# A change to a kernel

A Trainium2 kernel in Tile for eight cores. Each change is traced through the code before it is run; then its result is given, and at the end why.

## The inputs

From the reference program:

~~~python
D_MODEL = 2048
BATCH = 1
SEQ = 256
DEPTH = 2
N_MIXERS = 2
N_SSM_LAYERS = (DEPTH + 1) // 2
N_ATTN_LAYERS = DEPTH // 2
SSM_EXPAND = 2
D_INNER = SSM_EXPAND * D_MODEL
SSM_HEAD_DIM = 64
SSM_HEADS = D_INNER // SSM_HEAD_DIM
SSM_GROUPS = 8
SSM_STATE = 128
CONV_WIDTH = 4
CHUNK = 128
CONV_DIM = D_INNER + 2 * SSM_GROUPS * SSM_STATE
IN_PROJ_DIM = D_INNER + CONV_DIM + SSM_HEADS
ATTN_GROUPS = ((128, 1), (512, 4), (2048, 16))
N_ATTN_GROUPS = len(ATTN_GROUPS)
HEADS_PER_GROUP = 16
ATTN_HEAD_DIM = 64
ATTN_WIDTH = HEADS_PER_GROUP * ATTN_HEAD_DIM
QKV_DIM = 3 * N_ATTN_GROUPS * ATTN_WIDTH
D_FF = 4 * D_MODEL
EPS = 1e-5
kernel_name = "hybrid_ssd_dilated_alibi_trunk"
_drawn_inputs = setup_float32
def setup_float32(seed: int = 0) -> dict:
    key = jax.random.key(0)
    ks = jax.random.split(key, 20)
    f32 = jnp.float32
    nS, nA, L = N_SSM_LAYERS, N_ATTN_LAYERS, DEPTH
    def normal(k, shape, scale):
        return jax.random.normal(k, shape, f32) * scale
    x = jax.random.normal(ks[0], (BATCH, SEQ, D_MODEL), f32)
    norm_mix = 1.0 + normal(ks[1], (L, D_MODEL), 0.02)
    norm_mlp = 1.0 + normal(ks[2], (L, D_MODEL), 0.02)
    ssm_w_in = normal(ks[3], (nS, D_MODEL, IN_PROJ_DIM), D_MODEL ** -0.5)
    ssm_conv_w = normal(ks[4], (nS, CONV_WIDTH, CONV_DIM), CONV_WIDTH ** -0.5)
    ssm_conv_b = normal(ks[5], (nS, CONV_DIM), 0.02)
    dt0 = jnp.exp(jax.random.uniform(ks[6], (nS, SSM_HEADS), f32,
                                     math.log(1e-3), math.log(1e-1)))
    ssm_dt_bias = dt0 + jnp.log(-jnp.expm1(-dt0))
    ssm_a_log = jnp.log(jax.random.uniform(ks[7], (nS, SSM_HEADS), f32, 1.0, 16.0))
    ssm_d = 1.0 + normal(ks[8], (nS, SSM_HEADS), 0.02)
    ssm_norm_w = 1.0 + normal(ks[9], (nS, D_INNER), 0.02)
    ssm_w_out = normal(ks[10], (nS, D_INNER, D_MODEL), D_INNER ** -0.5)
    attn_w_qkv = normal(ks[11], (nA, D_MODEL, QKV_DIM), D_MODEL ** -0.5)
    attn_w_o = normal(ks[12], (nA, ATTN_WIDTH, D_MODEL), ATTN_WIDTH ** -0.5)
    mlp_w1 = normal(ks[13], (L, D_MODEL, D_FF), D_MODEL ** -0.5)
    mlp_w2 = normal(ks[14], (L, D_FF, D_MODEL), D_FF ** -0.5)
    final_norm = 1.0 + normal(ks[15], (D_MODEL,), 0.02)
    return {"x": x, "norm_mix": norm_mix, "norm_mlp": norm_mlp,
            "ssm_w_in": ssm_w_in, "ssm_conv_w": ssm_conv_w, "ssm_conv_b": ssm_conv_b,
            "ssm_dt_bias": ssm_dt_bias, "ssm_a_log": ssm_a_log, "ssm_d": ssm_d,
            "ssm_norm_w": ssm_norm_w, "ssm_w_out": ssm_w_out,
            "attn_w_qkv": attn_w_qkv, "attn_w_o": attn_w_o,
            "mlp_w1": mlp_w1, "mlp_w2": mlp_w2, "final_norm": final_norm}
def setup_float32(seed=0):
    import zlib
    import numpy as np
    out = dict(_drawn_inputs(seed))
    spreads = {}
    factors = {'norm_mlp': 2.763, 'ssm_d': 5.63, 'ssm_norm_w': 3.545, 'final_norm': 2.749}
    for name, (base, spread) in spreads.items():
        noise = np.random.default_rng([zlib.crc32(name.encode()), seed]).standard_normal(out[name].shape)
        drawn = base * np.exp(spread * noise) if base else spread * noise
        out[name] = __import__('jax').numpy.asarray(drawn.astype(out[name].dtype))
    for name, factor in factors.items():
        out[name] = (out[name] * factor).astype(out[name].dtype)
    return out
def setup_inputs():
    return {k: jnp.asarray(v).astype(jnp.bfloat16) for k, v in setup_float32(0).items()}
~~~

## The kernel

This version passes the check below.

~~~python
import numpy as np
import ml_dtypes
from concourse import mybir, bass
BF = mybir.dt.bfloat16
F32 = mybir.dt.float32
I32 = mybir.dt.int32
ACT = mybir.ActivationFunctionType
ALU = mybir.AluOpType
AX = mybir.AxisListType
CORES = ("core_a", "core_b", "hbm")
EPS = 1e-5
NEG = -1e30
DEPTH = 3
def input_shard_spec():
    return {
        "ssm_w_out": (None, CORES, None),
        "attn_w_o": (None, CORES, None),
        "mlp_w1": (None, None, CORES),
        "mlp_w2": (None, CORES, None),
    }
def _consts():
    i = np.arange(128)
    ident = np.eye(128)
    uincl = (i[:, None] <= i[None, :]).astype(np.float64)
    lstrict = (i[:, None] > i[None, :]).astype(np.float64)
    mean = np.full((128, 128), 1.0 / 2048)
    sel = (i[:, None] % 16 == np.arange(16)[None, :]).astype(np.float64)
    main = np.concatenate([ident, uincl, lstrict, mean, sel], 1)
    j = np.arange(256)
    dist = 128 + i[:, None] - j[None, :]
    masks = []
    for win, dil in ((128, 1), (512, 4), (2048, 16)):
        ok = (dist >= 0) & (dist <= win) & (dist % dil == 0)
        masks.append(np.where(ok, 0.0, NEG))
    negdist = np.where(dist >= 0, -dist, 0)
    attn = np.concatenate([negdist] + masks, 1)
    expand = np.zeros((8, 512))
    for c in range(512):
        expand[c // 64, c] = 1
    n = 48
    sl = np.exp2(-8.0 * np.arange(1, n + 1) / n).reshape(3, 16)
    slopes = np.stack([np.concatenate([sl[:, 2 * c], sl[:, 2 * c + 1]]) for c in range(8)])
    b = lambda a: np.ascontiguousarray(a.astype(ml_dtypes.bfloat16))
    return b(main), b(attn), b(expand), np.ascontiguousarray(slopes.astype(np.float32))
def kernel(tc, ins, outs):
    nc = tc.nc
    PS = bass.MemoryType.PSUM
    c_main, c_attn, c_exp, c_slope = _consts()
    d_main = nc.inline_tensor(c_main, name="cmain")
    d_attn = nc.inline_tensor(c_attn, name="cattn")
    d_exp = nc.inline_tensor(c_exp, name="cexp")
    d_slope = nc.inline_tensor(c_slope, name="cslope")
    from contextlib import ExitStack
    with ExitStack() as es:
        P = es.enter_context(tc.tile_pool(name="p", bufs=1))
        W = es.enter_context(tc.tile_pool(name="w", bufs=1))
        T = es.enter_context(tc.tile_pool(name="t", bufs=2))
        ACC = es.enter_context(tc.tile_pool(name="acc", bufs=6, space=PS))
        SM = es.enter_context(tc.tile_pool(name="sm", bufs=2, space=PS))
        es.enter_context(nc.allow_low_precision("bf16 kernel"))
        ET = mybir.EngineType
        es.enter_context(tc.manual_schedule(engines={ET.PE, ET.Activation, ET.DVE, ET.SP}))
        def acc(shape, dt=F32, nm="acc"):
            return ACC.tile(shape, dt, name=nm, tag="acc")
        def sm(shape, dt=F32, nm="sm"):
            return SM.tile(shape, dt, name=nm, tag="sm")
        xf = []
        for h in range(2):
            t = W.tile([128, 2048], BF, name=f"xf{h}", tag=f"w2_3_{h}")
            xf.append(t)
        aq = nc.scalar
        rows = lambda ap: ap.rearrange("(m p) -> m p", p=128)
        vn = P.tile([128, 128], BF, name="vn")
        vec = P.tile([128, 128], BF, name="vec")
        nc.vector.memset(vn[:], 0.0)
        nc.vector.memset(vec[:], 0.0)
        epst = P.tile([128, 1], F32, name="epst")
        nc.vector.memset(epst[:], EPS)
        warm = P.tile([128, 1], F32, name="warm")
        nc.scalar.activation(warm[:], epst[:], ACT.Sqrt)
        pidg = nc.gpsimd.partition_id()
        nc.sync.dma_start(out=xf[0][:], in_=ins["x"][0, 0:128, :])
        aq.dma_start(out=vn[0:32, :], in_=ins["norm_mix"].rearrange("l (m p) -> (l m) p", p=128))
        cm = P.tile([128, 528], BF, name="cm")
        nc.sync.dma_start(out=cm[:], in_=d_main[:, :])
        ident, uincl, lstrict, meanm, sel = (cm[:, 0:128], cm[:, 128:256], cm[:, 256:384], cm[:, 384:512], cm[:, 512:528])
        aq.dma_start(out=vn[32:64, :], in_=ins["norm_mlp"].rearrange("l (m p) -> (l m) p", p=128))
        aq.dma_start(out=vn[64:80, :], in_=rows(ins["final_norm"][:]))
        expd = P.tile([8, 512], BF, name="expd")
        aq.dma_start(out=expd[:], in_=d_exp[:, :])
        nc.sync.dma_start(out=xf[1][:], in_=ins["x"][0, 128:256, :])
        pid = nc.sync.partition_id()
        hv = P.tile([128, 16], BF, name="hv")
        nc.gpsimd.dma_start(out=hv[:, 0:8], in_=ins["ssm_dt_bias"][0:1, bass.ds(pidg * 8, 8)].broadcast_to([128, 8]))
        nc.gpsimd.dma_start(out=hv[:, 8:16], in_=ins["ssm_a_log"][0:1, bass.ds(pidg * 8, 8)].broadcast_to([128, 8]))
        cw, cb_ = ins["ssm_conv_w"], ins["ssm_conv_b"]
        nc.gpsimd.dma_start(out=vec[0:16, :], in_=cw[0, :, bass.ds(pidg * 512, 512)].rearrange("t (m p) -> t m p", p=128))
        cwb = cw[0].rearrange("t (a c) -> t a c", c=1024)
        nc.gpsimd.dma_start(out=vec[16:24, :], in_=cwb[:, 4:6, bass.ds(pidg * 128, 128)])
        nc.gpsimd.dma_start(out=vec[24:28, :], in_=rows(cb_[0, bass.ds(pidg * 512, 512)]))
        nc.gpsimd.dma_start(out=vec[28:30, :], in_=cb_[0].rearrange("(a c) -> a c", c=1024)[4:6, bass.ds(pidg * 128, 128)])
        nc.gpsimd.dma_start(out=vec[30:34, :], in_=rows(ins["ssm_norm_w"][0, bass.ds(pidg * 512, 512)]))
        dsk = P.tile([8, 1], BF, name="dsk")
        nc.gpsimd.dma_start(out=dsk[:], in_=ins["ssm_d"][0, bass.ds(pidg * 8, 8)].rearrange("(p o) -> p o", o=1))
        win = ins["ssm_w_in"]
        chain = []
        gate = []
        def wload(out, in_):
            d = nc.sync.dma_start(out=out, in_=in_)
            while gate:
                tc.add_manual_dep(d.ins, gate.pop().ins.name,
                                  mybir.DependencyInfo(mybir.DependencyClass.Sync, mybir.DependencyReason.DATA), reason="after exchange")
            if len(chain) >= DEPTH:
                tc.add_manual_dep(d.ins, chain[-DEPTH].ins.name,
                                  mybir.DependencyInfo(mybir.DependencyClass.Sync, mybir.DependencyReason.DATA), reason="queue depth")
            chain.append(d)
        def wtile(tag, shape):
            return W.tile(shape, BF, name=tag, tag=tag)
        def kview(ap):
            return ap.rearrange("(k p) c -> p k c", p=128)
        wx = []
        for q in range(4):
            t = wtile(f"s{q}", [128, 4, 512])
            wload(out=t[:], in_=kview(win[0, q * 512:(q + 1) * 512, bass.ds(pid * 512 + 4096, 512)]))
            wx.append(t)
        wdt = wtile("wdt", [128, 16, 8])
        wload(out=wdt[:], in_=kview(win[0, :, bass.ds(pid * 8 + 10240, 8)]))
        wbc = []
        for b in range(2):
            t = wtile(f"bc{b}", [128, 16, 128])
            wload(out=t[:], in_=kview(win[0, :, bass.ds(pid * 128 + 8192 + b * 1024, 128)]))
            wbc.append(t)
        xo = W.tile([32, 2048], BF, name="xo", tag="w2_2_1")
        nc.sync.dma_start(out=xo[:], in_=ins["x"][0].rearrange("(h t) f -> h t f", h=2)[:, bass.ds(pid * 16, 16), :])
        wz = []
        for q in range(4):
            t = wtile(f"s{4 + q}", [128, 4, 512])
            wload(out=t[:], in_=kview(win[0, q * 512:(q + 1) * 512, bass.ds(pid * 512, 512)]))
            wz.append(t)
        wout = []
        for n in range(4):
            t = wtile(f"wo{n}", [128, 4, 512])
            wload(out=t[:], in_=kview(ins["ssm_w_out"][0, :, n * 512:(n + 1) * 512]))
            wout.append(t)
        def load_mlp(l, w1, w2):
            for fh in range(2):
                for q in range(4):
                    t = wtile(f"w1_{fh}_{q}", [128, 4, 512])
                    w1[fh][q] = t
                    wload(out=t[:], in_=kview(ins["mlp_w1"][l, q * 512:(q + 1) * 512, fh * 512:(fh + 1) * 512]))
                    yield 1
            for n in range(4):
                for q in range(2):
                    t = wtile(f"w2_{n}_{q}", [128, 4, 512])
                    w2[n][q] = t
                    wload(out=t[:], in_=kview(ins["mlp_w2"][l, q * 512:(q + 1) * 512, n * 512:(n + 1) * 512]))
                    yield 1
        rsb = [P.tile([128, 2048], BF, name=f"rsb{h}") for h in range(2)]
        agb = [P.tile([128, 8, 256], BF, name=f"agb{h}") for h in range(2)]
        shared = [t[:] for t in rsb + agb]
        cc = es.enter_context(tc.collective(replica_groups=[list(range(8))], shared_outs=shared, sems=16))
        sems = list(cc.sems)
        def do_ag(h, src):
            s = sems.pop(0)
            inc = cc.remote_dma_broadcast_einops(agb[h][:], src[:], remote_sem=s, repeat="R p f -> S p R f")
            cc.wait_inc(s, inc, acquire=[agb[h][:]])
        def do_rs(h, src):
            s = sems.pop(0)
            inc = cc.remote_dma_broadcast_einops(rsb[h][:], src[:], remote_sem=s, rearrange="R (S a) f -> S (R a) f")
            cc.wait_inc(s, inc, acquire=[rsb[h][:]])
        def rsqrt(out, ms, scale, n, tg):
            v = T.tile([128, n], F32, name="rv", tag="rv" + tg)
            nc.scalar.activation(v[:], ms, ACT.Sqrt, scale=scale, bias=epst[:])
            nc.vector.reciprocal(out, v[:])
        dgx = []
        def xin(h):
            jk = T.tile([128, 2048], BF, name="jk", tag="y4", bufs=2)
            ss = T.tile([128, 2], F32, name="ss")
            nc.scalar.activation(jk[:, 0:1024], xf[h][:, 0:1024], ACT.Square, accum_out=ss[:, 0:1])
            nc.vector.scalar_tensor_tensor(jk[:, 1024:2048], xf[h][:, 1024:2048], 1.0, xf[h][:, 1024:2048],
                                           op0=ALU.mult, op1=ALU.mult, accum_out=ss[:, 1:2])
            st = T.tile([128, 1], F32, name="st")
            nc.vector.tensor_tensor(st[:], ss[:, 0:1], ss[:, 1:2], op=ALU.add)
            r0 = T.tile([128, 1], F32, name="r0")
            rsqrt(r0[:], st[:], 1.0 / 2048, 1, f"x{h}")
            d = T.tile([128, 128], BF, name="dgx")
            nc.vector.tensor_scalar(d[:], ident, r0[:], None, op0=ALU.mult)
            dgx.append(d)
        def xtrans(h):
            for i in range(4):
                pt = acc([128, 4, 128], nm="pt")
                for k in range(4):
                    nc.tensor.matmul(pt[:, k], lhsT=xf[h][:, (i * 4 + k) * 128:(i * 4 + k + 1) * 128], rhs=dgx[h][:], start=True, stop=True)
                if i % 2 == 0:
                    nc.vector.tensor_tensor(agb[h][:].rearrange("p r (k t) -> p k r t", t=16)[:, i * 4:i * 4 + 4],
                                            pt[:].rearrange("p k (r t) -> p k r t", t=16),
                                            vt[:, i * 4:i * 4 + 4].unsqueeze(2).unsqueeze(3).broadcast_to([128, 4, 8, 16]), op=ALU.mult)
                else:
                    for k in range(4):
                        c = i * 4 + k
                        nc.scalar.activation(agb[h][:, :, c * 16:(c + 1) * 16], pt[:, k].rearrange("p (r t) -> p r t", t=16),
                                             ACT.Copy, scale=vt[:, c:c + 1])
        xin(0)
        vt = P.tile([128, 128], F32, name="vt")
        pv = sm([128, 80], F32, "pv")
        nc.tensor.matmul(pv[:], lhsT=vn[:], rhs=cm[:, 0:80], start=True, stop=True)
        nc.vector.tensor_copy(vt[:, 0:80], pv[:])
        xtrans(0)
        xin(1)
        id8 = P.tile([8, 8], F32, name="id8")
        nc.vector.tensor_copy(id8[:], cm[0:8, 0:8])
        xT = P.tile([128, 2, 16, 16], F32, name="xT")
        def xown():
            px = acc([128, 16, 32], nm="px")
            for m in range(16):
                nc.tensor.matmul(px[:, m, :], lhsT=xo[:, m * 128:(m + 1) * 128], rhs=cm[0:32, 0:32], start=True, stop=True)
            for h in range(2):
                nc.vector.tensor_copy(xT[:, h], px[:, :, h * 16:(h + 1) * 16])
        NS = [None, None]
        LAST = [None, None]
        def norm1(h, g0):
            sq = T.tile([128, 16, 16], BF, name="sq", tag=f"sq{h}", bufs=1)
            nc.scalar.activation(sq[:], xT[:, h], ACT.Square)
            gx = T.tile([128, 16, 16], F32, name="gx", tag=f"gx{h}", bufs=1)
            nc.vector.tensor_tensor(gx[:], xT[:, h], vt[:, g0:g0 + 16].unsqueeze(2).broadcast_to([128, 16, 16]), op=ALU.mult)
            NS[h] = sq, gx
        def norm2(h):
            sq, gx = NS[h]
            pst = sm([128, 16], F32, "pst")
            for m in range(16):
                nc.tensor.matmul(pst[:], lhsT=meanm, rhs=sq[:, m, :], start=m == 0, stop=m == 15)
            r = T.tile([128, 16], F32, name="r", tag=f"r{h}")
            rsqrt(r[:], pst[:], 1.0, 16, f"n{h}")
            hm = T.tile([128, 256], BF, name="hm", tag=f"hm{h}", bufs=1)
            LAST[0] = nc.vector.tensor_tensor(hm[:].rearrange("p (m t) -> p m t", m=16), gx[:], r[:].unsqueeze(1).broadcast_to([128, 16, 16]), op=ALU.mult)
            return hm
        def hk(h, k):
            return agb[h][:, :, k * 16:(k + 1) * 16]
        ngA = P.tile([128, 8], F32, name="ngA")
        dch = P.tile([128, 4], F32, name="dch")
        dgD = P.tile([128, 4, 128], BF, name="dgD")
        dgW = wtile("dgb", [128, 24, 128])
        def prep():
            pv2 = sm([128, 34], F32, "pv2")
            nc.tensor.matmul(pv2[:], lhsT=vec[:], rhs=cm[:, 0:34], start=True, stop=True)
            nc.vector.tensor_copy(vt[:, 80:114], pv2[:])
            nc.scalar.activation(ngA[:], hv[:, 8:16], ACT.Exp)
            nc.vector.tensor_scalar(ngA[:], ngA[:], -1.0, None, op0=ALU.mult)
            pd = sm([128, 4], F32, "pd")
            for m in range(4):
                nc.tensor.matmul(pd[:, m:m + 1], lhsT=expd[:, m * 128:(m + 1) * 128], rhs=dsk[:], start=True, stop=True)
            nc.vector.tensor_copy(dch[:], pd[:])
            for t in range(4):
                for m in range(6):
                    c = 80 + 4 * t + m if m < 4 else 96 + 2 * t + m - 4
                    nc.vector.tensor_scalar(dgW[:, t * 6 + m], ident, vt[:, c:c + 1], None, op0=ALU.mult)
            for m in range(4):
                nc.vector.tensor_scalar(dgD[:, m], ident, dch[:, m:m + 1], None, op0=ALU.mult)
        uT = P.tile([128, 6, 260], BF, name="uT")
        nc.vector.memset(uT[:, :, 0:4], 0.0)
        state = P.tile([128, 512], BF, name="state")
        def b3(ap, n, m):
            return ap.unsqueeze(2).broadcast_to([128, n, m])
        R = [{}, {}]
        def dt1(h):
            r = R[h]
            pdq = sm([8, 128], F32, "pdq")
            for k in range(16):
                nc.tensor.matmul(pdq[:], lhsT=wdt[:, k, :], rhs=hk(h, k), start=k == 0, stop=k == 15)
            r["dq"] = T.tile([8, 128], F32, name="dq")
            nc.vector.tensor_copy(r["dq"][:], pdq[:])
        def dt2(h):
            r = R[h]
            pdt = sm([128, 8], F32, "pdt")
            nc.tensor.matmul(pdt[:], lhsT=r["dq"][:], rhs=id8[:], start=True, stop=True)
            d0 = T.tile([128, 8], F32, name="d0")
            nc.vector.tensor_tensor(d0[:], pdt[:], hv[:, 0:8], op=ALU.add)
            dt = r["dt"] = T.tile([128, 8], F32, name="dt")
            nc.scalar.activation(dt[:], d0[:], ACT.Softplus)
            a = T.tile([128, 8], F32, name="a")
            nc.vector.tensor_tensor(a[:], dt[:], ngA[:], op=ALU.mult)
            ah = r["ah"] = T.tile([128, 8], BF, name="ah")
            nc.vector.tensor_copy(ah[:], a[:])
            al = r["al"] = T.tile([128, 8], BF, name="al")
            nc.vector.tensor_tensor(al[:], a[:], ah[:], op=ALU.subtract)
        def dt3(h):
            r = R[h]
            ah, al = r["ah"], r["al"]
            pc = sm([128, 16], F32, "pc")
            nc.tensor.matmul(pc[:, 0:8], lhsT=uincl, rhs=ah[:], start=True, stop=False, skip_group_check=True)
            nc.tensor.matmul(pc[:, 0:8], lhsT=uincl, rhs=al[:], start=False, stop=True, skip_group_check=True)
            nc.tensor.matmul(pc[:, 8:16], lhsT=lstrict, rhs=ah[:], start=False, stop=False, skip_group_check=True)
            nc.tensor.matmul(pc[:, 8:16], lhsT=lstrict, rhs=al[:], start=False, stop=True, skip_group_check=True)
            ec = r["ec"] = T.tile([128, 16], F32, name="ec")
            nc.scalar.activation(ec[:], pc[:], ACT.Exp)
            aU = r["aU"] = T.tile([128, 2, 8, 128], BF, name="aU", tag="y4", bufs=2)
            ub = uincl.unsqueeze(1).broadcast_to([128, 8, 128])
            nc.vector.tensor_tensor(aU[:, 0], ub, b3(ah[:], 8, 128), op=ALU.mult)
            nc.vector.tensor_tensor(aU[:, 1], ub, b3(al[:], 8, 128), op=ALU.mult)
        def dt4(h):
            r = R[h]
            LT = r["LT"] = T.tile([128, 8, 128], BF, name="LT", tag="b2", bufs=5)
            for g in range(2):
                pl = acc([128, 4, 128], nm="pl")
                for v in range(2):
                    nc.tensor.matmul(pl[:], lhsT=lstrict, rhs=r["aU"][:, v, g * 4:(g + 1) * 4, :], start=v == 0, stop=v == 1)
                nc.scalar.activation(LT[:, g * 4:(g + 1) * 4], pl[:], ACT.Exp)
        def s1x(h):
            o = 4 + h * 128
            pxx = acc([128, 4, 128], nm="pxx")
            for k in range(16):
                for m in range(4):
                    nc.tensor.matmul(pxx[:, m], lhsT=wx[k // 4][:, k % 4, m * 128:(m + 1) * 128], rhs=hk(h, k),
                                     start=(k == 0 and m == 0), stop=k == 15, skip_group_check=True)
                    yield 1
            nc.scalar.activation(uT[:, 0:4, o:o + 128], pxx[:], ACT.Copy)
        def s1bc(h):
            o = 4 + h * 128
            pbc = acc([128, 2, 128], nm="pbc")
            for b in range(2):
                for k in range(16):
                    nc.tensor.matmul(pbc[:, b], lhsT=wbc[b][:, k, :], rhs=hk(h, k),
                                     start=(k == 0 and b == 0), stop=k == 15, skip_group_check=True)
                    yield 1
            nc.vector.tensor_copy(uT[:, 4:6, o:o + 128], pbc[:])
        def s1z(h):
            r = R[h]
            pz = acc([128, 4, 128], nm="pz")
            for k in range(16):
                for m in range(4):
                    nc.tensor.matmul(pz[:, m], lhsT=wz[k // 4][:, k % 4, m * 128:(m + 1) * 128], rhs=hk(h, k),
                                     start=(k == 0 and m == 0), stop=k == 15, skip_group_check=True)
                    yield 1
            zs = r["zs"] = T.tile([128, 4, 128], BF, name="zs", tag="b1", bufs=6)
            nc.scalar.activation(zs[:], pz[:], ACT.Silu)
        def conv(h):
            o = 4 + h * 128
            xs = R[h]["xs"] = T.tile([128, 6, 128], BF, name="xs")
            for g, ms in enumerate(((4, 5), (0, 1, 2, 3))):
                pcv = acc([128, 4, 128], nm="pcv")
                for i, m in enumerate(ms):
                    for t in range(4):
                        nc.tensor.matmul(pcv[:, i], lhsT=dgW[:, t * 6 + m, :], rhs=uT[:, m, o - 3 + t:o + 125 + t],
                                         start=t == 0, stop=t == 3)
                for i, m in enumerate(ms):
                    nc.scalar.activation(xs[:, m], pcv[:, i], ACT.Silu, bias=vt[:, 104 + m:105 + m])
        def ssd1(h):
            r = R[h]
            xs, dt, LT = r["xs"], r["dt"], r["LT"]
            pcb = sm([128, 128], F32, "pcb")
            nc.tensor.matmul(pcb[:], lhsT=xs[:, 4], rhs=xs[:, 5], start=True, stop=True)
            cbm = T.tile([128, 128], BF, name="cbm")
            nc.vector.tensor_tensor(cbm[:], pcb[:], uincl, op=ALU.mult)
            M = r["M"] = T.tile([128, 8, 128], BF, name="M", tag="b2", bufs=5)
            nc.vector.tensor_tensor(M[:], LT[:], cbm[:].unsqueeze(1).broadcast_to([128, 8, 128]), op=ALU.mult)
            pxt = sm([128, 5, 128], BF, "pxt")
            for m in range(4):
                nc.tensor.transpose(pxt[:, m], xs[:, m], ident)
            if h == 0:
                nc.tensor.transpose(pxt[:, 4], xs[:, 4], ident)
                btk = r["btk"] = T.tile([128, 128], BF, name="btk", tag="b1", bufs=6)
                nc.scalar.copy(btk[:], pxt[:, 4])
            xdt = r["xdt"] = T.tile([128, 512], BF, name="xdt", tag="b1", bufs=6)
            nc.vector.tensor_tensor(xdt[:].rearrange("p (j d) -> p j d", j=8), pxt[:, 0:4].rearrange("p m (j d) -> p (m j) d", d=64),
                                    b3(dt[:], 8, 64), op=ALU.mult)
        def ssd2(h):
            r = R[h]
            xs, ec, M, xdt = r["xs"], r["ec"], r["M"], r["xdt"]
            py = acc([128, 512], nm="py")
            for m in range(4):
                nc.tensor.matmul(py[:, m * 128:(m + 1) * 128], lhsT=xs[:, m], rhs=dgD[:, m, :], start=m == 0, stop=False, skip_group_check=True)
            for j in range(8):
                nc.tensor.matmul(py[:, j * 64:(j + 1) * 64], lhsT=M[:, j, :], rhs=xdt[:, j * 64:(j + 1) * 64], start=False, stop=True, skip_group_check=True)
            ygb = r["ygb"] = T.tile([128, 512], BF, name="ygb", tag="b1", bufs=6)
            if h == 0:
                nc.vector.tensor_copy(ygb[:], py[:])
            else:
                po = acc([128, 512], nm="poff")
                nc.tensor.matmul(po[:], lhsT=xs[:, 5], rhs=state[:], start=True, stop=True)
                t1 = T.tile([128, 512], F32, name="t1", tag="f3", bufs=2)
                nc.vector.tensor_tensor(t1[:].rearrange("p (j d) -> p j d", j=8), po[:].rearrange("p (j d) -> p j d", j=8),
                                        b3(ec[:, 0:8], 8, 64), op=ALU.mult)
                nc.vector.tensor_tensor(ygb[:], t1[:], py[:], op=ALU.add)
        def ssd_state(h):
            r = R[h]
            xdd = T.tile([128, 512], BF, name="xdd", tag="b1", bufs=6)
            nc.vector.tensor_tensor(xdd[:].rearrange("p (j d) -> p j d", j=8), r["xdt"][:].rearrange("p (j d) -> p j d", j=8),
                                    b3(r["ec"][:, 8:16], 8, 64), op=ALU.mult)
            pst = acc([128, 512], nm="pstt")
            nc.tensor.matmul(pst[:], lhsT=r["btk"][:], rhs=xdd[:], start=True, stop=True)
            nc.scalar.copy(state[:], pst[:])
        def ssd3(h):
            r = R[h]
            pyt = sm([128, 4, 128], BF, "pyt")
            for m in range(4):
                nc.tensor.transpose(pyt[:, m], r["ygb"][:, m * 128:(m + 1) * 128], ident)
            yg = T.tile([128, 4, 128], F32, name="yg", tag="f3", bufs=2)
            nc.vector.tensor_tensor(yg[:], pyt[:], r["zs"][:], op=ALU.mult)
            ysq = r["ysq"] = T.tile([128, 4, 128], BF, name="ysq", tag="b1", bufs=6)
            nc.scalar.activation(ysq[:], yg[:], ACT.Square)
            yT = r["yT"] = T.tile([128, 4, 128], BF, name="yT", tag="b1", bufs=6)
            nc.vector.tensor_tensor(yT[:], yg[:], b3(vt[:, 110:114], 4, 128), op=ALU.mult)
        def evac(n, dst, src, scale=None):
            if n % 2:
                if scale is None:
                    i = nc.vector.tensor_copy(dst, src)
                else:
                    i = nc.vector.tensor_scalar(dst, src, scale, None, op0=ALU.mult)
            else:
                if scale is None:
                    i = nc.scalar.copy(dst, src)
                else:
                    i = nc.scalar.activation(dst, src, ACT.Copy, scale=scale)
            LAST[n % 2] = i
        def outp(h):
            r = R[h]
            pss = sm([128, 1], F32, "pss")
            for m in range(4):
                nc.tensor.matmul(pss[:], lhsT=r["ysq"][:, m], rhs=meanm[:, 0:1], start=m == 0, stop=m == 3)
            ry = T.tile([128, 1], F32, name="ry")
            rsqrt(ry[:], pss[:], 4.0, 1, f"y{h}")
            ys = T.tile([128, 2048], BF, name="ys", tag="y4", bufs=2)
            for n in range(4):
                pw = acc([128, 512], nm="pw")
                for k in range(4):
                    nc.tensor.matmul(pw[:], lhsT=r["yT"][:, k], rhs=wout[n][:, k, :], start=k == 0, stop=k == 3)
                    yield 4
                evac(n, ys[:, n * 512:(n + 1) * 512], pw[:], ry[:])
            do_rs(h, ys)
        def fold(h):
            pf = acc([128, 16, 16], nm="pf")
            for m in range(16):
                nc.tensor.matmul(pf[:, m], lhsT=rsb[h][:, m * 128:(m + 1) * 128], rhs=sel, start=True, stop=True)
            nc.vector.tensor_tensor(xT[:, h], xT[:, h], pf[:], op=ALU.add)
        def step1(h, g0):
            fold(h)
            norm1(h, g0)
        def step2(h):
            do_ag(h, norm2(h))
        def mlp1(h, w1):
            aT = R[h]["aT"] = T.tile([128, 8, 128], BF, name="aT", tag="b2", bufs=5)
            for fh in range(2):
                pa = acc([128, 4, 128], nm="pa")
                for k in range(16):
                    for f in range(4):
                        nc.tensor.matmul(pa[:, f], lhsT=w1[fh][k // 4][:, k % 4, f * 128:(f + 1) * 128], rhs=hk(h, k),
                                         start=(k == 0 and f == 0), stop=k == 15, skip_group_check=True)
                        yield 1
                rl = T.tile([128, 4, 128], F32, name="rl", tag="f3", bufs=2)
                nc.scalar.activation(rl[:], pa[:], ACT.Relu)
                nc.vector.tensor_tensor(aT[:, fh * 4:(fh + 1) * 4], rl[:], rl[:], op=ALU.mult)
        def mlp2(h, w2):
            aT = R[h]["aT"]
            ys = T.tile([128, 2048], BF, name="ys", tag="y4", bufs=2)
            pws = [acc([128, 512], nm="pw") for _ in range(2)]
            for f in range(8):
                for n in range(2):
                    nc.tensor.matmul(pws[n][:], lhsT=aT[:, f], rhs=w2[n][f // 4][:, f % 4, :], start=f == 0, stop=f == 7)
                    yield 4
            for n in range(2):
                evac(n, ys[:, n * 512:(n + 1) * 512], pws[n][:])
            for n in range(2, 4):
                pw = acc([128, 512], nm="pw")
                for f in range(8):
                    nc.tensor.matmul(pw[:], lhsT=aT[:, f], rhs=w2[n][f // 4][:, f % 4, :], start=f == 0, stop=f == 7)
                    yield 4
                evac(n, ys[:, n * 512:(n + 1) * 512], pw[:])
            do_rs(h, ys)
        kT = P.tile([128, 3, 256], BF, name="kT")
        vk = P.tile([128, 2, 3, 128], BF, name="vk")
        qp = [[P.tile([128, 3, 128], BF, name=f"qp{h}{e}") for e in range(2)] for h in range(2)]
        for h in range(2):
            nc.gpsimd.memset(qp[h][0][64:128], 0.0)
            nc.gpsimd.memset(qp[h][1][0:64], 0.0)
        w1a, w2a, w1b, w2b = ([[None] * 4 for _ in range(n)] for n in (2, 4, 2, 4))
        def prep_bias():
            for e in range(2):
                for g in range(3):
                    nc.vector.scalar_tensor_tensor(LD["bias"][:, e, g], LD["ca"][:, 0], slp[:, e * 3 + g:e * 3 + g + 1], LD["ca"][:, 1 + g], op0=ALU.mult, op1=ALU.add)
        AS = [{}, {}]
        def qkv(h):
            for t in range(2):
                pq = acc([128, 3, 128], nm="pq")
                for g in range(3):
                    for k in range(16):
                        nc.tensor.matmul(pq[:, g], lhsT=wq[t * 3 + g][:, k, :], rhs=hk(h, k), start=k == 0, stop=k == 15)
                        yield 1
                if t == 0:
                    for e in range(2):
                        sl = slice(e * 64, e * 64 + 64)
                        if e == 0:
                            nc.scalar.activation(qp[h][e][sl], pq[sl], ACT.Copy, scale=0.125)
                        else:
                            nc.vector.tensor_scalar(qp[h][e][sl], pq[sl], 0.125, None, op0=ALU.mult)
                else:
                    nc.vector.tensor_copy(kT[:, :, h * 128:(h + 1) * 128], pq[:])
            pv_ = acc([128, 3, 128], nm="pvv")
            for g in range(3):
                for k in range(16):
                    nc.tensor.matmul(pv_[:, g], lhsT=wq[6 + g][:, k, :], rhs=hk(h, k), start=k == 0, stop=k == 15)
                    yield 1
            vT = AS[h]["vT"] = T.tile([128, 3, 128], BF, name="vT", tag="b2", bufs=5)
            nc.scalar.copy(vT[:], pv_[:])
        def vtrans(h):
            pvt = sm([128, 3, 128], BF, "pvt")
            for g in range(3):
                nc.tensor.transpose(pvt[:, g], AS[h]["vT"][:, g], ident)
            nc.scalar.copy(vk[:, h], pvt[:])
        def score(h, e):
            nk = 128 * (h + 1)
            sb = T.tile([128, 3, nk], F32, name="sb", tag="f3", bufs=2)
            for g in range(3):
                psc = acc([128, nk], nm="psc")
                nc.tensor.matmul(psc[:], lhsT=qp[h][e][:, g], rhs=kT[:, g, 0:nk], start=True, stop=True)
                nc.vector.tensor_tensor(sb[:, g], psc[:], LD["bias"][:, e, g, 256 - nk:256], op=ALU.add)
            nm = T.tile([128, 1], F32, name="nm")
            nc.vector.tensor_reduce(nm[:], sb[:], axis=AX.XY, op=ALU.max, negate=True)
            pe = T.tile([128, 3, nk], BF, name="pe", tag="b2", bufs=5)
            den = T.tile([128, 1], F32, name="den")
            nc.scalar.activation(pe[:], sb[:], ACT.Exp, bias=nm[:], accum_out=den[:])
            rd = T.tile([128, 1], F32, name="rd")
            nc.vector.reciprocal(rd[:], den[:])
            AS[h][e] = pe, rd
        def ptrans(h, e):
            pe, rd = AS[h][e]
            nb = 3 * (h + 1)
            ppt = acc([128, nb, 128], BF, nm="ppt")
            pef = pe[:].rearrange("p g k -> p (g k)")
            for b in range(nb):
                nc.tensor.transpose(ppt[:, b], pef[:, b * 128:(b + 1) * 128], ident)
            pT = T.tile([128, nb, 128], BF, name="pT", tag="b2", bufs=5)
            evac(e, pT[:], ppt[:])
            AS[h][e] = pT, rd
        def pval(h):
            nb = 3 * (h + 1)
            osb = AS[h]["o"] = T.tile([128, 128], BF, name="osb")
            for e in range(2):
                pT, rd = AS[h][e]
                pov = sm([128, 64], F32, "pov")
                for b in range(nb):
                    g, kb = divmod(b, h + 1)
                    nc.tensor.matmul(pov[:], lhsT=pT[:, b], rhs=vk[:, kb, g, e * 64:(e + 1) * 64],
                                     start=b == 0, stop=b == nb - 1)
                nc.vector.tensor_scalar(osb[:, e * 64:(e + 1) * 64], pov[:], rd[:], None, op0=ALU.mult)
        def otrans(h):
            pot = sm([128, 128], BF, "pot")
            nc.tensor.transpose(pot[:], AS[h]["o"][:], ident)
            oT = AS[h]["oT"] = T.tile([128, 128], BF, name="oT")
            nc.vector.tensor_copy(oT[:], pot[:])
        def wop(h):
            ys = T.tile([128, 2048], BF, name="ys", tag="y4", bufs=2)
            for n in range(4):
                pw = acc([128, 512], nm="pw")
                nc.tensor.matmul(pw[:], lhsT=AS[h]["oT"][:], rhs=LD["wo"][:, n, :], start=True, stop=True)
                evac(n, ys[:, n * 512:(n + 1) * 512], pw[:])
            do_rs(h, ys)
        def final(h):
            hm = norm2(h)
            ft = T.tile([16, 2048], BF, name="ft", tag="y4", bufs=2)
            for g in range(4):
                pft = acc([16, 4, 128], nm="pft")
                for i in range(4):
                    m = g * 4 + i
                    nc.tensor.matmul(pft[:, i], lhsT=hm[:, m * 16:(m + 1) * 16], rhs=ident, start=True, stop=True)
                if g % 2:
                    nc.vector.tensor_copy(ft[:, g * 512:(g + 1) * 512], pft[:].rearrange("p a b -> p (a b)"))
                else:
                    nc.scalar.copy(ft[:, g * 512:(g + 1) * 512], pft[:].rearrange("p a b -> p (a b)"))
            s = sems.pop(0)
            fin = agb[h][:].rearrange("p a b -> p (a b)")
            inc = cc.remote_dma_broadcast_einops(fin, ft[:], remote_sem=s, repeat="R p f -> S (R p) f")
            cc.wait_inc(s, inc, acquire=[fin])
            nc.sync.dma_start(out=outs[0][0, h * 128:(h + 1) * 128, :], in_=fin)
        wq = []
        slp = P.tile([128, 6], F32, name="slp")
        LD = {}
        def load_attn():
            qd = ins["attn_w_qkv"]
            QT = [f"s{i}" for i in range(8)] + ["wq8"]
            for b in range(9):
                t = wtile(QT[b], [128, 16, 128])
                wq.append(t)
                for q in range(2):
                    wload(out=t[:, q * 8:(q + 1) * 8], in_=kview(qd[0, q * 1024:(q + 1) * 1024, bass.ds(pid * 128 + b * 1024, 128)]))
                    yield 1
            ca = LD["ca"] = T.tile([128, 4, 256], BF, name="ca", tag="b2", bufs=5)
            wload(out=ca[:], in_=d_attn[:, :].rearrange("p (a b) -> p a b", a=4))
            wload(out=slp[:], in_=d_slope[bass.ds(pid, 1), :].broadcast_to([128, 6]))
            LD["bias"] = W.tile([128, 2, 3, 256], F32, name="bias", tag="dgb")
            yield 1
            LD["wo"] = wtile("wo0", [128, 4, 512])
            wload(out=LD["wo"][:], in_=ins["attn_w_o"][0].rearrange("p (n c) -> p n c", n=4))
            yield 1
        def gl(g, n=None):
            gate.extend([i for i in LAST if i is not None])
            run(g, n)
        def run(g, n=None):
            c = 0
            for u in g:
                c += u
                if n is not None and c >= n:
                    return
        def chain_gens(*gs):
            for g in gs:
                yield from g
        xa, bca, za = s1x(0), s1bc(0), s1z(0)
        xb, bcb, zb = s1x(1), s1bc(1), s1z(1)
        run(xa, 32)
        xtrans(1)
        run(xb, 32)
        run(xa, 16)
        run(xb, 16)
        prep()
        run(xa)
        run(xb)
        dt1(0)
        dt1(1)
        run(bca, 16)
        dt2(0)
        dt2(1)
        run(bca)
        run(bcb, 16)
        dt3(0)
        dt3(1)
        run(bcb)
        xown()
        dt4(0)
        run(za, 16)
        dt4(1)
        conv(0)
        run(za, 24)
        ssd1(0)
        run(za)
        conv(1)
        ssd2(0)
        run(zb, 8)
        ssd_state(0)
        ssd3(0)
        run(zb, 20)
        ssd1(1)
        ma_ = load_mlp(0, w1a, w2a)
        run(ma_, 14)
        run(outp(0))
        gl(ma_)
        run(zb)
        ssd2(1)
        step1(0, 32)
        ssd3(1)
        step2(0)
        la = load_attn()
        gl(la, 2)
        run(outp(1))
        gl(la, 2)
        ma, mb = chain_gens(mlp1(0, w1a), mlp2(0, w2a)), chain_gens(mlp1(1, w1a), mlp2(1, w2a))
        run(ma, 64)
        step1(1, 32)
        run(ma, 18)
        step2(1)
        gl(la, 9)
        run(ma)
        gl(la, 2)
        lb = load_mlp(1, w1b, w2b)
        run(mb, 64)
        step1(0, 16)
        run(mb, 18)
        step2(0)
        gl(la, 4)
        run(mb)
        gl(la)
        qa, qb = qkv(0), qkv(1)
        run(qa, 64)
        step1(1, 16)
        run(qa, 18)
        step2(1)
        prep_bias()
        gl(lb)
        run(qa)
        score(0, 0)
        score(0, 1)
        run(qb, 16)
        vtrans(0)
        run(qb, 14)
        ptrans(0, 0)
        run(qb, 8)
        ptrans(0, 1)
        run(qb, 12)
        pval(0)
        run(qb, 10)
        otrans(0)
        run(qb, 8)
        wop(0)
        run(qb)
        score(1, 0)
        vtrans(1)
        score(1, 1)
        step1(0, 48)
        ptrans(1, 0)
        step2(0)
        ma, mb = chain_gens(mlp1(0, w1b), mlp2(0, w2b)), chain_gens(mlp1(1, w1b), mlp2(1, w2b))
        ptrans(1, 1)
        pval(1)
        run(ma, 8)
        otrans(1)
        run(ma, 8)
        wop(1)
        run(ma, 54)
        step1(1, 48)
        run(ma, 18)
        step2(1)
        run(ma)
        run(mb, 70)
        step1(0, 64)
        run(mb, 18)
        final(0)
        run(mb)
        step1(1, 64)
        final(1)
~~~

## The check

Each version is built for the chip and then run in the instruction-level simulator with its race detector on. The run must end, and the outputs must be finite and agree with the reference within bounds. A version can fail by a data race, a semaphore race, a deadlock, NaN or inf, wrong values, a read of memory that it has not written, or a refusal by the build. The simulator fills memory that was never written with NaN and refuses most reads of bytes that still belong to an earlier tile. Tile gives a tile its slot at its first write; tiles of one tag take their slots in the order in which the code first writes them, while other ready work may be reordered; a deadlock over slots is found when the kernel is built. The race detector takes semaphore waits and drains, with what follows from them, as order. Queue order serves between TensorE's matmuls and transposes, except in the row-tile case below; on another engine it does not order a compute instruction's write after an earlier compute instruction's read, whatever the distance. It also counts as data races, when nothing orders them, two engines on one PSUM bank and 32-partition quadrant, reads included; two matmuls from different row tiles of one tiling mode into one bank and quadrant; and two Pool instructions in which different Q7 cores both read or both write the same 16 partitions, the cores being counted from each operand's start partition. A wait on an engine's compute instruction covers its earlier compute instructions. Most reads of SBUF or PSUM bytes last written under another tensor's name are refused, padding included.

## Change 1, to the kernel above

~~~diff
--- before.py
+++ after.py
@@ -158,12 +158,17 @@
         rsb = [P.tile([128, 2048], BF, name=f"rsb{h}") for h in range(2)]
         agb = [P.tile([128, 8, 256], BF, name=f"agb{h}") for h in range(2)]
         shared = [t[:] for t in rsb + agb]
-        cc = es.enter_context(tc.collective(replica_groups=[list(range(8))], shared_outs=shared, sems=16))
+        cc = es.enter_context(tc.collective(replica_groups=[list(range(8))], shared_outs=shared, sems=20))
         sems = list(cc.sems)
         def do_ag(h, src):
             s = sems.pop(0)
             inc = cc.remote_dma_broadcast_einops(agb[h][:], src[:], remote_sem=s, repeat="R p f -> S p R f")
             cc.wait_inc(s, inc, acquire=[agb[h][:]])
+        def do_rs2(h, c, src):
+            s = sems.pop(0)
+            cs = slice(c * 1024, (c + 1) * 1024)
+            inc = cc.remote_dma_broadcast_einops(rsb[h][:, cs], src[:, cs], remote_sem=s, rearrange="R (S a) f -> S (R a) f")
+            cc.wait_inc(s, inc, acquire=[rsb[h][:, cs]])
         def do_rs(h, src):
             s = sems.pop(0)
             inc = cc.remote_dma_broadcast_einops(rsb[h][:], src[:], remote_sem=s, rearrange="R (S a) f -> S (R a) f")
@@ -172,6 +177,15 @@
             v = T.tile([128, n], F32, name="rv", tag="rv" + tg)
             nc.scalar.activation(v[:], ms, ACT.Sqrt, scale=scale, bias=epst[:])
             nc.vector.reciprocal(out, v[:])
+        def rsqrt_dve(out, ms, scale, n, tg):
+            v = T.tile([128, n], F32, name="rv", tag="rv" + tg)
+            w = T.tile([128, n], F32, name="rw", tag="rw" + tg)
+            nc.vector.tensor_scalar(v[:], ms, scale, EPS, op0=ALU.mult, op1=ALU.add)
+            nc.vector.tensor_scalar(out.bitcast(I32), v[:].bitcast(I32), -0.5, 1597463007.0, op0=ALU.mult, op1=ALU.add)
+            for _ in range(2):
+                nc.vector.scalar_tensor_tensor(w[:], out, -0.5, out, op0=ALU.mult, op1=ALU.mult)
+                nc.vector.tensor_tensor(w[:], w[:], v[:], op=ALU.mult)
+                nc.vector.scalar_tensor_tensor(out, w[:], 1.5, out, op0=ALU.add, op1=ALU.mult)
         dgx = []
         def xin(h):
             jk = T.tile([128, 2048], BF, name="jk", tag="y4", bufs=2)
@@ -418,7 +432,7 @@
             for m in range(4):
                 nc.tensor.matmul(pss[:], lhsT=r["ysq"][:, m], rhs=meanm[:, 0:1], start=m == 0, stop=m == 3)
             ry = T.tile([128, 1], F32, name="ry")
-            rsqrt(ry[:], pss[:], 4.0, 1, f"y{h}")
+            (rsqrt if h else rsqrt_dve)(ry[:], pss[:], 4.0, 1, f"y{h}")
             ys = T.tile([128, 2048], BF, name="ys", tag="y4", bufs=2)
             for n in range(4):
                 pw = acc([128, 512], nm="pw")
@@ -449,7 +463,7 @@
                 rl = T.tile([128, 4, 128], F32, name="rl", tag="f3", bufs=2)
                 nc.scalar.activation(rl[:], pa[:], ACT.Relu)
                 nc.vector.tensor_tensor(aT[:, fh * 4:(fh + 1) * 4], rl[:], rl[:], op=ALU.mult)
-        def mlp2(h, w2):
+        def mlp2(h, w2, last=False):
             aT = R[h]["aT"]
             ys = T.tile([128, 2048], BF, name="ys", tag="y4", bufs=2)
             pws = [acc([128, 512], nm="pw") for _ in range(2)]
@@ -459,13 +473,18 @@
                     yield 4
             for n in range(2):
                 evac(n, ys[:, n * 512:(n + 1) * 512], pws[n][:])
+            if last:
+                do_rs2(h, 0, ys)
             for n in range(2, 4):
                 pw = acc([128, 512], nm="pw")
                 for f in range(8):
                     nc.tensor.matmul(pw[:], lhsT=aT[:, f], rhs=w2[n][f // 4][:, f % 4, :], start=f == 0, stop=f == 7)
                     yield 4
                 evac(n, ys[:, n * 512:(n + 1) * 512], pw[:])
-            do_rs(h, ys)
+            if last:
+                do_rs2(h, 1, ys)
+            else:
+                do_rs(h, ys)
         kT = P.tile([128, 3, 256], BF, name="kT")
         vk = P.tile([128, 2, 3, 128], BF, name="vk")
         qp = [[P.tile([128, 3, 128], BF, name=f"qp{h}{e}") for e in range(2)] for h in range(2)]
@@ -509,12 +528,14 @@
         def score(h, e):
             nk = 128 * (h + 1)
             sb = T.tile([128, 3, nk], F32, name="sb", tag="f3", bufs=2)
+            mx = T.tile([128, 3], F32, name="mx")
             for g in range(3):
                 psc = acc([128, nk], nm="psc")
                 nc.tensor.matmul(psc[:], lhsT=qp[h][e][:, g], rhs=kT[:, g, 0:nk], start=True, stop=True)
-                nc.vector.tensor_tensor(sb[:, g], psc[:], LD["bias"][:, e, g, 256 - nk:256], op=ALU.add)
+                nc.vector.tensor_tensor_reduce(sb[:, g], psc[:], LD["bias"][:, e, g, 256 - nk:256], scale=1.0, scalar=3.0 * NEG,
+                                               op0=ALU.add, op1=ALU.max, accum_out=mx[:, g:g + 1])
             nm = T.tile([128, 1], F32, name="nm")
-            nc.vector.tensor_reduce(nm[:], sb[:], axis=AX.XY, op=ALU.max, negate=True)
+            nc.vector.tensor_reduce(nm[:], mx[:], axis=AX.X, op=ALU.max, negate=True)
             pe = T.tile([128, 3, nk], BF, name="pe", tag="b2", bufs=5)
             den = T.tile([128, 1], F32, name="den")
             nc.scalar.activation(pe[:], sb[:], ACT.Exp, bias=nm[:], accum_out=den[:])
@@ -554,23 +575,50 @@
                 nc.tensor.matmul(pw[:], lhsT=AS[h]["oT"][:], rhs=LD["wo"][:, n, :], start=True, stop=True)
                 evac(n, ys[:, n * 512:(n + 1) * 512], pw[:])
             do_rs(h, ys)
-        def final(h):
-            hm = norm2(h)
-            ft = T.tile([16, 2048], BF, name="ft", tag="y4", bufs=2)
-            for g in range(4):
+        FN = [{}, {}]
+        def fin_fold(h, c):
+            f = FN[h]
+            if c == 0:
+                f["sq"] = T.tile([128, 16, 16], BF, name="sq", tag=f"sq{h}", bufs=1)
+                f["gx"] = T.tile([128, 16, 16], BF, name="gxb", tag=f"hm{h}", bufs=1)
+                f["ft"] = T.tile([16, 2048], BF, name="ft", tag="y4", bufs=2)
+            ms = slice(c * 8, c * 8 + 8)
+            pf = acc([128, 8, 16], nm="pf")
+            for i in range(8):
+                m = c * 8 + i
+                nc.tensor.matmul(pf[:, i], lhsT=rsb[h][:, m * 128:(m + 1) * 128], rhs=sel, start=True, stop=True)
+            nc.vector.tensor_tensor(xT[:, h, ms], xT[:, h, ms], pf[:], op=ALU.add)
+            nc.vector.tensor_tensor(f["gx"][:, ms], xT[:, h, ms], vt[:, 64 + c * 8:72 + c * 8].unsqueeze(2).broadcast_to([128, 8, 16]), op=ALU.mult)
+            nc.scalar.activation(f["sq"][:, ms], xT[:, h, ms], ACT.Square)
+        def fin_trans(h, c):
+            f = FN[h]
+            f[c] = []
+            for g in range(2):
                 pft = acc([16, 4, 128], nm="pft")
                 for i in range(4):
-                    m = g * 4 + i
-                    nc.tensor.matmul(pft[:, i], lhsT=hm[:, m * 16:(m + 1) * 16], rhs=ident, start=True, stop=True)
-                if g % 2:
-                    nc.vector.tensor_copy(ft[:, g * 512:(g + 1) * 512], pft[:].rearrange("p a b -> p (a b)"))
-                else:
-                    nc.scalar.copy(ft[:, g * 512:(g + 1) * 512], pft[:].rearrange("p a b -> p (a b)"))
+                    m = c * 8 + g * 4 + i
+                    nc.tensor.matmul(pft[:, i], lhsT=f["gx"][:, m], rhs=ident, start=True, stop=True)
+                f[c].append(pft)
+        def fin_stat(h):
+            f = FN[h]
+            pst = sm([16, 1], F32, "pst")
+            for m in range(16):
+                nc.tensor.matmul(pst[:], lhsT=f["sq"][:, m], rhs=meanm[:, 0:1], start=m == 0, stop=m == 15)
+            v = T.tile([16, 1], F32, name="fv")
+            nc.scalar.activation(v[:], pst[:], ACT.Sqrt, bias=epst[0:16])
+            r = f["r"] = T.tile([16, 1], F32, name="fr")
+            nc.vector.reciprocal(r[:], v[:])
+        def fin_out(h, c):
+            f = FN[h]
+            for g in range(2):
+                dst = f["ft"][:, c * 1024 + g * 512:c * 1024 + (g + 1) * 512]
+                evac(g, dst, f[c][g][:].rearrange("p a b -> p (a b)"), f["r"][:])
             s = sems.pop(0)
-            fin = agb[h][:].rearrange("p a b -> p (a b)")
-            inc = cc.remote_dma_broadcast_einops(fin, ft[:], remote_sem=s, repeat="R p f -> S (R p) f")
+            cs = slice(c * 1024, (c + 1) * 1024)
+            fin = agb[h][:].rearrange("p a b -> p (a b)")[:, cs]
+            inc = cc.remote_dma_broadcast_einops(fin, f["ft"][:, cs], remote_sem=s, repeat="R p f -> S (R p) f")
             cc.wait_inc(s, inc, acquire=[fin])
-            nc.sync.dma_start(out=outs[0][0, h * 128:(h + 1) * 128, :], in_=fin)
+            nc.sync.dma_start(out=outs[0][0, h * 128:(h + 1) * 128, cs], in_=fin)
         wq = []
         slp = P.tile([128, 6], F32, name="slp")
         LD = {}
@@ -638,19 +686,19 @@
         ssd3(0)
         run(zb, 20)
         ssd1(1)
+        run(zb)
         ma_ = load_mlp(0, w1a, w2a)
-        run(ma_, 14)
+        run(ma_, 10)
         run(outp(0))
-        gl(ma_)
-        run(zb)
+        gl(ma_, 4)
         ssd2(1)
         step1(0, 32)
         ssd3(1)
         step2(0)
         la = load_attn()
-        gl(la, 2)
+        gl(ma_)
         run(outp(1))
-        gl(la, 2)
+        gl(la, 3)
         ma, mb = chain_gens(mlp1(0, w1a), mlp2(0, w2a)), chain_gens(mlp1(1, w1a), mlp2(1, w2a))
         run(ma, 64)
         step1(1, 32)
@@ -673,30 +721,34 @@
         run(qa, 18)
         step2(1)
         prep_bias()
-        gl(lb)
+        gl(lb, 8)
         run(qa)
         score(0, 0)
         score(0, 1)
         run(qb, 16)
         vtrans(0)
-        run(qb, 14)
+        run(qb, 20)
         ptrans(0, 0)
         run(qb, 8)
         ptrans(0, 1)
+        run(qb, 14)
+        pval(0)
+        run(qb, 14)
+        otrans(0)
         run(qb, 12)
-        pval(0)
-        run(qb, 10)
-        otrans(0)
-        run(qb, 8)
         wop(0)
+        gl(lb, 3)
+        run(qb, 12)
+        score(1, 0)
+        score(1, 1)
+        run(qb, 24)
+        step1(0, 48)
         run(qb)
-        score(1, 0)
-        vtrans(1)
-        score(1, 1)
-        step1(0, 48)
         ptrans(1, 0)
         step2(0)
-        ma, mb = chain_gens(mlp1(0, w1b), mlp2(0, w2b)), chain_gens(mlp1(1, w1b), mlp2(1, w2b))
+        gl(lb)
+        vtrans(1)
+        ma, mb = chain_gens(mlp1(0, w1b), mlp2(0, w2b, True)), chain_gens(mlp1(1, w1b), mlp2(1, w2b, True))
         ptrans(1, 1)
         pval(1)
         run(ma, 8)
@@ -708,10 +760,20 @@
         run(ma, 18)
         step2(1)
         run(ma)
-        run(mb, 70)
-        step1(0, 64)
-        run(mb, 18)
-        final(0)
+        run(mb, 50)
+        fin_fold(0, 0)
+        fin_fold(0, 1)
+        run(mb, 20)
+        fin_trans(0, 0)
+        fin_stat(0)
+        fin_trans(0, 1)
+        fin_out(0, 0)
+        fin_out(0, 1)
         run(mb)
-        step1(1, 64)
-        final(1)
+        fin_fold(1, 0)
+        fin_trans(1, 0)
+        fin_fold(1, 1)
+        fin_stat(1)
+        fin_trans(1, 1)
+        fin_out(1, 0)
+        fin_out(1, 1)
~~~

### Trace

1. The diff in order.
 - `sems=16` becomes 20.
 - `do_rs2` sends and acquires one 1024-column half of `rsb[h]`.
 - `rsqrt_dve` adds tag `rwy0` and int32 views, and serves `outp(0)`.
 - `mlp2(..., last)` splits the last exchange into two.
 - `score` uses `tensor_tensor_reduce` into a new `mx` [128,3].
 - `final` becomes `fin_fold`, `fin_trans`, `fin_stat` and `fin_out`, on tags `sq{h}`, `hm{h}`, `y4`, `acc` and `sm`.
 - Main sequence: `run(zb)` moves up, `ma_`, `la` and `lb` loads are re-split, `qb` counts change, `score(1,*)` and `vtrans(1)` move, and the tail is rewritten.

2. Semaphores. `do_rs`: `outp` 2, first `mlp2` 2, `wop` 2, so 6. `do_rs2`: 2 halves times 2 values of h, so 4. `do_ag`: `step2` is called six times, so 6. `fin_out`: 4. The total is 20, which equals `sems=20`. Each is popped once, so no wait shares its increments with another exchange.

3. `rsqrt_dve`. With v = 4·ms + EPS, the guess is bits·(−0.5) + 1597463007, computed in fp32 and written through an int32 view. Each of two rounds sets w = −0.5·y·y, then w·v, then (w + 1.5)·y, which is Newton's step. The only PSUM operand is `ms`, alone in its instruction. v, w and `out` are written before they are read. The values hold to far better than bf16.

4. Does `do_rs2` overwrite a half of `rsb[h]` that a peer still reads? The previous reader is `fold(h)` in `step1(h, 48)`. Each core's `do_ag` depends on its fold through `norm1` and `norm2`, and every core's `mlp1(h)` needs all eight broadcasts through `acquire=[agb[h][:]]`. `do_rs2` follows that `mlp1`, so the old read is over. Shapes: [128,1024] with S=8 and a=16 gives 16 rows from each of 8 senders, which is 128.

5. `tensor_tensor_reduce`: one PSUM input (`psc`), one SBUF input (`bias`), output in SBUF, seed −3e30. Distance 0 is unmasked in all three groups, so each column of `mx` holds a real score. All three columns are written before the `AX.X` reduce. The negated maximum equals the earlier one.

6. Final phase, slots. At `fin_trans(0, 0)` the live `acc` tiles are the `pa` of `mb` (70 units, second fh) and then four `pft`: five of six once the two `pf` have been read. `ft` for h=0 is first written before the `ys` of `mlp2(1)`, so `y4` goes wop's `ys`, ma's `ys`, `ft`, mb's `ys`, `ft`, and each needed slot belongs to a sender whose broadcast precedes it. `gxb` takes the 512-byte `hm{h}` slot after its all-gather has read it.

7. Final phase, values and remote writes. `pst` [16,1] comes from `lhsT=sq[:, m]` [128,16] against a mean column over 16 m. `pft` [16,128] has tokens on partitions, so `f["r"]` [16,1] scales the right rows. Each `pft` matmul has `start=True` on its own columns. The Trainium skill's PSUM page says such a matmul clears bits over the bank and not data, and nothing accumulates there. Can `fin_out` land in `agb[h]` while a peer's `mlp1(h)` reads it? Its data need `fin_stat`, which needs both halves from every peer, sent after that peer's `mlp1(h)`.

8. Load generators. `ma_`: 10 + 4 + the last 2 = 16, complete before `run(ma, 64)`. `la`: 3+9+2+4 = 18 covers all nine `wq` tiles, and `gl(la)` adds `ca`, `slp` and `wo` before `qkv`. `lb`: 8+3+rest, complete before the last `mlp1`. Every gate and every chain dependency names an earlier instruction, so no cycle forms.

9. `run(zb)` ahead of the loads puts `zs` of h=1 after `xdt` of h=1, as before. With six `b1` slots, `xdt`(1) takes `btk`(0)'s slot and `zs`(1) takes `xdt`(0)'s, both finished in `ssd_state(0)` or earlier.

10. Moved attention reads. `score(1, 0)` now stands before `qb` has ended. It reads `rhs=kT[:, g, 0:nk]` with nk = 256, that is columns 0..255, and `qp[1][0]`. Columns 128..255 have one writer: `nc.vector.tensor_copy(kT[:, :, h * 128:(h + 1) * 128], pq[:])` in `qkv(1)`, in the t=1 branch. Has the generator emitted it by then?

11. Counting `qb`. Each t yields 3·16 = 48 units, one after each matmul, and the copy stands after the loops. So t=0 covers units 1..48, t=1 covers 49..96, v covers 97..144. The runs before `score(1, 0)` are 16, 20, 8, 14, 14, 12 and 12, with running sums 16, 36, 44, 58, 72, 84, 96. `run` returns as soon as `c >= n`, so exactly 96 units have been taken.

12. Where does it stop at 96? The generator is suspended at the `yield 1` after matmul g=2, k=15 of t=1. The code after the loops runs only on the next resume. The `qp` evacuations for t=0 were emitted when unit 49 was taken, so `qp[1]` is ready. The `kT` copy for h=1 is not emitted. The next resume is `run(qb, 24)`, after both `score(1, 0)` and `score(1, 1)`.

13. Could anything else have filled those columns? `kT` is `P.tile([128, 3, 256])`, allocated once; `qkv(0)` wrote columns 0..127 only, and no memset covers it (only `qp` has memsets). Could the scheduler place the copy first? The reads are traced earlier than that write, so the recorded dependency makes the copy wait for the reads. The old sequence called `run(qb)` to the end before `score(1, 0)`, which had emitted the copy; that is what the move removes.

14. Effect: on every core the first `psc` matmul of `score(1, 0)` reads columns 128..255 of `kT` for g=0, never written and NaN-filled. If the read itself were let through, NaN would enter `sb` and the outputs.

15. Remaining moved reads: `vtrans(1)` and `ptrans(1, *)` come after `run(qb)`, which writes `vT`, and `pval(1)` follows `vtrans(1)`. These are in order.

16. Weighing: the exchanges, slots and final norm hold. The one fault is a read one generator step ahead of its writer, certain on every schedule. The forecast is a read of unwritten memory; NaN is the nearest other label for the same event.

Verdict before the run: it reads memory that it has not written, or goes out of bounds (chance of passing: 4 in 100).

### Result

The version read memory that it had not written, or went out of bounds.

~~~text
concourse.bass_interp.WorkerFailure: Worker process crashed during simulation: 1 (exit code 1), 2 (exit code 1), 4 (exit code 1), 5 (exit code 1), 6 (exit code 1), 7 (exit code 1), 8 (exit code 1)
Worker 1 raised RuntimeError: Attempt to read data for sbuf tensor kT_251 (id: 57) accessed memory that's partially uninitialized
(The other workers' errors are in this exception's `raised`, and on stderr.)
~~~

## Trying a fix

Steps 10 to 14 found it. The tensor `kT_251` in worker 1's message is `kT`, partially uninitialized because columns 128..255 lack the h=1 copy at unit 96. The repair puts each evacuation before its last counted yield, keeping all counts and leaving `pvv` unopened.

~~~diff
--- before.py
+++ after.py
@@ -504,5 +504,6 @@
                     for k in range(16):
                         nc.tensor.matmul(pq[:, g], lhsT=wq[t * 3 + g][:, k, :], rhs=hk(h, k), start=k == 0, stop=k == 15)
-                        yield 1
+                        if g * 16 + k < 47:
+                            yield 1
                 if t == 0:
                     for e in range(2):
@@ -514,4 +515,5 @@
                 else:
                     nc.vector.tensor_copy(kT[:, :, h * 128:(h + 1) * 128], pq[:])
+                yield 1
             pv_ = acc([128, 3, 128], nm="pvv")
             for g in range(3):
~~~

Each t still yields 48 units, and unit 96 now comes after the `kT` copy, so both `score(1, *)` calls read written columns. No `acc` tile of `qb` stays open across their six `psc` tiles. The other runs keep their stopping points. The remaining risk is a hidden fault in code that the failed run did not reach: `tensor_tensor_reduce` in `score(1, *)`, or the split final exchanges. Steps 5 to 7 found those sound, so a pass is likelier than not. Chance of passing: 80 in 100.

The patched version passed the check.

The run confirms that both `score(1, *)` calls now read written columns and that the exchanges and final norm of the change hold in the check; the patched version was not run on a chip. The patch cures the fault: each evacuation of `pq` is emitted before its last counted yield, and every count and the moved calls stay. Only the `kT` copy had to move, since the t=0 evacuations were already emitted when unit 49 was taken. `pvv` still evacuates after its last yield, safely, since `run(qb)` precedes `vtrans(1)`.

## Why change 1 failed

The deciding rule comes from the code: a statement after a `yield` is emitted only on the next resume, and Tile orders a read only after writes already traced. Before the change, `run(qb)` emptied the generator ahead of `score(1, 0)`. The refusal of unwritten bytes is the check's.

A chip would be harmed: by the code, the scores of the second token half would use whatever SBUF held in those columns, giving wrong values (not run).

The trace in hindsight. The forecast was right. Steps 10 to 13 decided it.

Step 9 is false: "`xdt`(1) takes `btk`(0)'s slot and `zs`(1) takes `xdt`(0)'s". The first writes on `b1` run `btk`(0), `xdt`(0), `zs`(0), `ygb`(0), `xdd`, `ysq`(0), `yT`(0), `xdt`(1), `zs`(1). `yT`(0) is the seventh of these first writes over six slots, so it takes a freed slot ahead of `xdt`(1) and `zs`(1), which step 9 leaves out. `btk`(0), `xdt`(0), `zs`(0), `ygb`(0) and `xdd` are last read in `ssd3(0)` or earlier, some of them later than "finished in `ssd_state(0)` or earlier", but still before `ssd1(1)`, so the conclusion holds. In step 13 the words "only `qp` has memsets" are too wide: `vn`, `vec`, `epst` and `uT` have them too, but none covers `kT`, so that conclusion holds as well.

The result settles the label that step 16 left open: the read itself was refused before NaN could spread. The patched version, which differs only in where `qkv` yields, passed, so the check met no second fault.

To carry over. When calls that advance a generator are recounted and a consumer is moved between them, sum the units up to that consumer and check whether the evacuation after the last `yield` of the needed group has been emitted, since stopping exactly on the group's last unit leaves it out.
